# Two-layer transformer trunk with retention, softmax attention and gated convolutional feed-forward

A Trainium2 kernel in Tile, and a series of changes to it. Each change is traced through the code, then its result is given.

The kernel flattens both layers into a list of units, each of which multiplies two 128-row blocks of a weight matrix, 512 columns wide, with transposed activations held in SBUF. Weights arrive by DMA into `raw` slots, and ScalarE and VectorE split each into a high and a low F32R part in `prepare`, two units ahead of `multiply`, so that three partial products stand in for one float32 product. Accumulators and transposes share eight PSUM slots of tag `bank`. When a chunk's last unit is multiplied, its `done` function evacuates the accumulators, and `later` and `at_unit` place attention, retention and normalisation steps behind chosen units. The pools `attn` and `attnw` are open during attention and `ffn` and `ffnw` during the feed-forward part, while data dependences and slot releases supply the waits between engines.

## The inputs

The reference program's inputs, by name, type and shape:

~~~text
x: float32 [1, 256, 2048]
ln1_g: float32 [2, 2048]
w_in: float32 [2, 2048, 7168]
ret_norm_g: float32 [2, 4, 256]
q_norm_g: float32 [2, 128]
k_norm_g: float32 [2, 128]
w_out: float32 [2, 2048, 2048]
ln2_g: float32 [2, 2048]
w_gate: float32 [2, 2048, 5632]
w_up: float32 [2, 2048, 5632]
conv_w: float32 [2, 3, 5632]
conv_b: float32 [2, 5632]
w_down: float32 [2, 5632, 2048]
~~~

## The kernel

This version passes the check below.

~~~python
from contextlib import ExitStack
import numpy as np
import concourse.bass as bass
import concourse.tile as tile
from concourse import mybir
from concourse.masks import make_identity
from concourse._compat import with_exitstack
F32 = mybir.dt.float32
F32R = mybir.dt.float32r
AF = mybir.ActivationFunctionType
OP = mybir.AluOpType
AX = mybir.AxisListType
P = 128
S = 256
D = 2048
L = 2
KD = D // P
IN_COLS = 7168
RH, RDK = 4, 256
MH, MDH = 8, 128
FF = 5632
KF = FF // P
NC = 512
UK = 2
EPS = 1e-6
MASKED = -2.56e32
@with_exitstack
def trunk(ctx, tc, x, ln1_g, w_in, ret_norm_g, q_norm_g, k_norm_g, w_out, ln2_g,
          w_gate, w_up, conv_w, conv_b, w_down, decay, dneg, out):
    nc = tc.nc
    pe, act, dve, pool = nc.tensor, nc.scalar, nc.vector, nc.gpsimd
    xin = x[0].rearrange("(a p) d -> p a d", p=P)
    xout = out[0].rearrange("(a p) d -> p a d", p=P)
    const = ctx.enter_context(tc.tile_pool(name="const", bufs=1))
    wpool = ctx.enter_context(tc.tile_pool(name="wpool", bufs=3))
    tmp = ctx.enter_context(tc.tile_pool(name="tmp", bufs=2))
    psum = ctx.enter_context(tc.tile_pool(name="psum", bufs=8, space=bass.MemoryType.PSUM))
    ctx.enter_context(tc.manual_schedule())
    def bank():
        return psum.tile([P, 512], F32, tag="bank", name="bank")
    def f(ap):
        return ap.bitcast(F32)
    def split(hi, lo, src, scale=None):
        if scale is None:
            act.activation(hi, src, AF.Copy)
            dve.tensor_tensor(lo, src, f(hi), op=OP.subtract)
        else:
            act.activation(hi, src, AF.Copy, scale=scale)
            dve.scalar_tensor_tensor(lo, src, scale, f(hi), op0=OP.mult, op1=OP.subtract)
    def mm3(o, a_hi, a_lo, b_hi, b_lo, first, last, **kw):
        pe.matmul(o, a_hi, b_hi, start=first, stop=False, **kw)
        pe.matmul(o, a_hi, b_lo, start=False, stop=False, **kw)
        pe.matmul(o, a_lo, b_hi, start=False, stop=last, **kw)
    xs = const.tile([P, 2, D], F32, name="xs")
    ident = const.tile([P, P], F32, name="ident")
    make_identity(nc, ident)
    staging = tc.tile_pool(name="staging", bufs=1)
    stage = staging.__enter__().tile([P, 5, P], F32, name="stage")
    rows = [[], [], [], [], []]
    def put(t, ap):
        n = ap.shape[0]
        at = sum(r for r in rows[t])
        nc.gpsimd.dma_start(stage[at:at + n, t, :], ap)
        rows[t].append(n)
        return at
    nc.sync.dma_start(xs[:, :, 0:NC], xin[:, :, 0:NC])
    g1_at = put(0, ln1_g.rearrange("l (k p) -> (l k) p", p=P))
    g2_at = put(0, ln2_g.rearrange("l (k p) -> (l k) p", p=P))
    gr_at = put(0, ret_norm_g.rearrange("l h (k p) -> (l h k) p", p=P))
    gq_at = put(0, q_norm_g)
    gk_at = put(0, k_norm_g)
    for l in range(L):
        put(1 + 2 * l, conv_w[l, 0].rearrange("(k p) -> k p", p=P))
        put(1 + 2 * l, conv_w[l, 1].rearrange("(k p) -> k p", p=P))
        put(2 + 2 * l, conv_w[l, 2].rearrange("(k p) -> k p", p=P))
        put(2 + 2 * l, conv_b[l].rearrange("(k p) -> k p", p=P))
    par = const.tile([P, 5, P], F32, name="par")
    dn = const.tile([P, 384], F32, name="dn")
    nc.gpsimd.dma_start(dn, dneg)
    mhalf = const.tile([P, 8], F32, name="mhalf")
    pool.memset(mhalf, -0.5)
    ssx = const.tile([P, 2, 4], F32, name="ssx")
    junk = const.tile([P, NC], mybir.dt.bfloat16, name="junk")
    def params(ts):
        for t in ts:
            n = sum(rows[t])
            pt = bank()
            pe.transpose(pt[:, :n], stage[:n, t, :], ident[:n, :n])
            dve.tensor_copy(par[:, t, :n], pt[:, :n])
    def pcol(t, at):
        return par[:, t, at:at + 1]
    units = []
    slots = {}
    pre = {}
    now = [0]
    def later(n, fn, *a):
        slots.setdefault(now[0] + n, []).append((fn, a))
    def at_unit(i, fn, *a):
        slots.setdefault(i, []).append((fn, a))
    def chunk(w, col, kts, lhs, mode, done):
        box = {}
        n = len(kts)
        for u in range(0, n, UK):
            units.append((w, kts[u][0], col, lhs, [k for _, k in kts[u:u + UK]], mode,
                          box, u == 0, u + UK >= n, done))
    hT = {}
    yT = {}
    gT = {}
    def h_of(k):
        return hT[k // 4][:, k % 4]
    def y_of(k):
        return yT["t"][:, k]
    def g_of(k):
        return gT["t"][:, k]
    def finalize(c, l, which):
        add, last = fin_acc.pop("acc", None), l == L
        cs = slice(c * NC, (c + 1) * NC)
        if add is not None:
            for t in range(2):
                dve.tensor_tensor(xs[:, t, cs], add[t], xs[:, t, cs], op=OP.add)
                if last:
                    nc.sync.dma_start(xout[:, t, cs], xs[:, t, cs])
        if last:
            return
        for t in range(2):
            act.activation(junk, xs[:, t, cs], AF.Square, accum_out=ssx[:, t, c:c + 1])
    fin_acc = {}
    def transposed(c, l, which):
        hT[c] = const.tile([P, 4, 2, S], F32R, tag=f"h{c}", name=f"h{c}")
        cs = c * NC
        base = (g1_at if which == 1 else g2_at) + l * KD + 4 * c
        for b in range(2):
            pt = bank().rearrange("p (k t) -> p k t", k=2)
            for kk in range(2):
                k = 2 * b + kk
                for t in range(2):
                    pe.transpose(pt[:, kk, t * P:(t + 1) * P], xs[:, t, cs + k * P:cs + (k + 1) * P], ident)
            for kk in range(2):
                k = 2 * b + kk
                split(hT[c][:, k, 0], hT[c][:, k, 1], pt[:, kk], pcol(0, base + k))
    row = {}
    def row_factor():
        ms = tmp.tile([P, 2], F32, tag="ms", name="ms")
        dve.tensor_reduce(ms, ssx, axis=AX.X, op=OP.add)
        dve.tensor_scalar(ms, ms, 1.0 / D, EPS, op0=OP.mult, op1=OP.add)
        r = const.tile([P, 2], F32, tag="rstd", name="rstd", bufs=2)
        pool.tensor_tensor(r, ms, mhalf[:, :2], op=OP.pow)
        row["r"] = r
    def row_square():
        r2 = const.tile([P, 2], F32, tag="r2", name="r2", bufs=2)
        dve.tensor_tensor(r2, row["r"], row["r"], op=OP.mult)
        row["r2"] = r2
    def row_bcast():
        pt = bank()
        for t in range(2):
            pe.transpose(pt[:, t * P:(t + 1) * P], row["r"][:, t:t + 1].to_broadcast([P, P]), ident)
        rb = const.tile([P, S], F32, tag="rb", name="rb")
        dve.tensor_copy(rb, pt[:, :S])
        row["rb"] = rb
    def norm_tail(l, which):
        row_factor()
        if which == 1:
            later(2, row_square)
        else:
            later(3, row_bcast)
    def x_done(c, l, which):
        def fn(acc):
            fin_acc["acc"] = acc
            finalize(c, l, which)
            if l < L:
                later(1, transposed, c, l, which)
                if c == 3:
                    norm_tail(l, which)
        return fn
    A = {}
    def open_attention():
        st = ExitStack()
        A["stack"] = st
        A["p"] = st.enter_context(tc.tile_pool(name="attn", bufs=1))
        A["w"] = st.enter_context(tc.tile_pool(name="attnw", bufs=1))
        yT["t"] = A["p"].tile([P, KD, 2, S], F32R, tag="yT", name="yT")
        A["dec"] = A["p"].tile([P, RH, 384], F32, tag="dec", name="dec")
        nc.gpsimd.dma_start(A["dec"], decay.rearrange("p (h c) -> p h c", h=RH))
    def close_attention():
        A.pop("stack").close()
    def moba_qk(l, hc, which):
        def fn(acc):
            raw = A["p"].tile([P, 2, 4, P], F32, tag="raw", name="raw")
            ss = A["w"].tile([P, 2, 4], F32, tag="ss", name="ss", bufs=2)
            for t in range(2):
                act.activation(raw[:, t], acc[t].rearrange("p (h d) -> p h d", h=4), AF.Copy)
                sq = A["p"].tile([P, 4, P], F32, tag="sq", name="sq")
                pool.tensor_tensor(sq, raw[:, t], raw[:, t], op=OP.mult)
                dve.tensor_reduce(ss[:, t], sq, axis=AX.X, op=OP.add)
            def factor():
                r, r2 = row["r"], row["r2"]
                for t in range(2):
                    dve.tensor_scalar(ss[:, t], ss[:, t], r2[:, t:t + 1], 1.0 / MDH, op0=OP.mult, op1=OP.mult)
                dve.tensor_scalar(ss, ss, EPS, None, op0=OP.add)
                fac = A["w"].tile([P, 2, 4], F32, tag=f"fac{which}", name="fac")
                pool.tensor_tensor(fac.rearrange("p a b -> p (a b)"), ss.rearrange("p a b -> p (a b)"),
                                   mhalf, op=OP.pow)
                A[which, "fac"] = fac
            def scale():
                r = row["r"]
                fac = A[which, "fac"]
                for t in range(2):
                    if which == "q":
                        dve.tensor_scalar(fac[:, t], fac[:, t], r[:, t:t + 1], MDH ** -0.5, op0=OP.mult, op1=OP.mult)
                    else:
                        dve.tensor_scalar(fac[:, t], fac[:, t], r[:, t:t + 1], None, op0=OP.mult)
                        dve.tensor_tensor(raw[:, t], raw[:, t],
                                          fac[:, t, :, None].to_broadcast([P, 4, P]), op=OP.mult)
            def turn():
                T = A["p"].tile([P, 4, 2, S], F32R, tag=f"{which}T", name=f"{which}T")
                A[which, "T"] = T
                g = pcol(0, (gq_at if which == "q" else gk_at) + l)
                for b in range(2):
                    pt = bank().rearrange("p (k t) -> p k t", k=2)
                    for hh in range(2):
                        for t in range(2):
                            pe.transpose(pt[:, hh, t * P:(t + 1) * P], raw[:, t, 2 * b + hh], ident)
                    split(T[:, 2 * b:2 * b + 2, 0], T[:, 2 * b:2 * b + 2, 1], pt, g)
            later(1, factor)
            later(2, scale)
            later(3, turn)
        return fn
    def v_done(key):
        def fn(acc):
            v = A["p"].tile([P, 2, 2, NC], F32R, tag=key, name=key)
            A[key] = v
            for t in range(2):
                split(v[:, t, 0], v[:, t, 1], acc[t], row["r"][:, t:t + 1])
        return fn
    def moba_head(h):
        hh = h % 4
        q, k, v = A["q", "T"], A["k", "T"], A["mv"]
        fac = A["q", "fac"]
        st = {}
        def scores():
            sc = bank()
            for t in range(2):
                ts, ks = slice(t * P, (t + 1) * P), slice(0, (t + 1) * P)
                mm3(sc[:, t * P:t * P + (t + 1) * P], q[:, hh, 0, ts], q[:, hh, 1, ts],
                    k[:, hh, 0, ks], k[:, hh, 1, ks], True, True)
            bias = A["w"].tile([P, 384], F32, tag="bias", name="bias")
            pool.tensor_scalar(bias, dn, 2.0 ** -(h + 1), None, op0=OP.mult)
            lg = A["w"].tile([P, 384], F32, tag="lg", name="lg")
            pr = A["w"].tile([P, 384], F32, tag="pr", name="pr")
            nm = A["w"].tile([P, 2], F32, tag="nm", name="nm", bufs=2)
            sm = A["w"].tile([P, 2], F32, tag="sm", name="sm", bufs=2)
            cols = (slice(0, P), slice(P, 384))
            for t, c in enumerate(cols):
                dve.scalar_tensor_tensor(lg[:, c], sc[:, c], fac[:, t, hh:hh + 1], bias[:, c],
                                         op0=OP.mult, op1=OP.add)
                dve.tensor_reduce(nm[:, t:t + 1], lg[:, c], axis=AX.X, op=OP.max, negate=True)
                act.activation(pr[:, c], lg[:, c], AF.Exp, bias=nm[:, t:t + 1], accum_out=sm[:, t:t + 1])
            st.update(pr=pr, sm=sm, cols=cols)
        def probs():
            pr, sm = st["pr"], st["sm"]
            inv = A["w"].tile([P, 2], F32, tag="inv", name="inv", bufs=2)
            dve.reciprocal(inv, sm)
            for t, c in enumerate(st["cols"]):
                dve.tensor_scalar(pr[:, c], pr[:, c], inv[:, t:t + 1], None, op0=OP.mult)
        def turn():
            pt = bank()
            for b in range(3):
                src = (0, P, 2 * P)[b]
                pe.transpose(pt[:, b * P:(b + 1) * P], st["pr"][:, src:src + P], ident)
            T = A["w"].tile([P, 2, 384], F32R, tag="pT", name="pT")
            split(T[:, 0], T[:, 1], pt[:, :384])
            st["T"] = T
        def values():
            T = st["T"]
            o = bank()
            vs = slice(hh * P, (hh + 1) * P)
            mm3(o[:, 0:S], v[:, 0, 0, vs], v[:, 0, 1, vs], T[:, 0, 0:S], T[:, 1, 0:S], True, False)
            mm3(o[:, P:S], v[:, 1, 0, vs], v[:, 1, 1, vs], T[:, 0, S:384], T[:, 1, S:384], False, True)
            y = yT["t"]
            split(y[:, 8 + h, 0], y[:, 8 + h, 1], o[:, :S])
        scores()
        later(1, probs)
        later(2, turn)
        later(4, values)
    def ret_qk(key):
        def fn(acc):
            T = A["p"].tile([P, 4, 2, S], F32R, tag=key, name=key)
            A[key] = T
            for b in range(2):
                split(T[:, 2 * b:2 * b + 2, 0], T[:, 2 * b:2 * b + 2, 1],
                      acc[b].rearrange("p (k t) -> p k t", k=2))
        return fn
    def gate_done(acc):
        G = A["p"].tile([P, 2, NC], F32, tag="rg", name="rg")
        A["rg"] = G
        for t in range(2):
            act.activation(G[:, t], acc[t], AF.Silu, scale=row["r"][:, t:t + 1])
    R = {}
    def ret_scores(h):
        hh = h % 2
        q, k = A["rq"], A["rk"]
        sc = bank()
        for b, (sl, tl, o) in enumerate(((slice(0, P), slice(0, S), slice(0, S)),
                                         (slice(P, S), slice(P, S), slice(S, 384)))):
            for kt in range(2):
                i = 2 * hh + kt
                mm3(sc[:, o], k[:, i, 0, sl], k[:, i, 1, sl], q[:, i, 0, tl], q[:, i, 1, tl], kt == 0, kt == 1)
        s = A["w"].tile([P, 384], F32, tag="rs", name="rs")
        T = A["w"].tile([P, 2, 384], F32R, tag="rT", name="rT")
        for b, o in enumerate((slice(0, S), slice(S, 384))):
            dve.scalar_tensor_tensor(s[:, o], sc[:, o], row["r"][:, b:b + 1], A["dec"][:, h, o],
                                     op0=OP.mult, op1=OP.mult)
        split(T[:, 0], T[:, 1], s)
        R[h, "T"] = T
    def ret_values(h):
        hh = h % 2
        T, v = R[h, "T"], A["rv"]
        vs = slice(hh * S, (hh + 1) * S)
        y = bank().rearrange("p (t e) -> p t e", t=2)
        mm3(y[:, 0], T[:, 0, 0:P], T[:, 1, 0:P], v[:, 0, 0, vs], v[:, 0, 1, vs], True, True)
        mm3(y[:, 1], T[:, 0, P:S], T[:, 1, P:S], v[:, 0, 0, vs], v[:, 0, 1, vs], True, False)
        mm3(y[:, 1], T[:, 0, S:384], T[:, 1, S:384], v[:, 1, 0, vs], v[:, 1, 1, vs], False, True)
        ss = A["w"].tile([P, 2], F32, tag="rss", name="rss", bufs=2)
        for t in range(2):
            act.activation(junk[:, :S], y[:, t], AF.Square, accum_out=ss[:, t:t + 1])
        dve.tensor_tensor(ss, ss, row["r2"], op=OP.mult)
        dve.tensor_scalar(ss, ss, 1.0 / RDK, EPS, op0=OP.mult, op1=OP.add)
        fac = A["w"].tile([P, 2], F32, tag="rfac", name="rfac", bufs=2)
        pool.tensor_tensor(fac, ss, mhalf[:, :2], op=OP.pow)
        pool.tensor_tensor(fac, fac, row["r"], op=OP.mult)
        R[h, "y"], R[h, "fac"] = y, fac
    def ret_gate(h):
        hh = h % 2
        y, fac, G = R[h, "y"], R[h, "fac"], A["rg"]
        z = A["w"].tile([P, 2, S], F32, tag="z", name="z")
        for t in range(2):
            dve.scalar_tensor_tensor(z[:, t], y[:, t], fac[:, t:t + 1], G[:, t, hh * S:(hh + 1) * S],
                                     op0=OP.mult, op1=OP.mult)
        R[h, "z"] = z
    def ret_turn(l, h):
        z = R[h, "z"]
        pt = bank().rearrange("p (k t) -> p k t", k=2)
        y = yT["t"]
        for kk in range(2):
            for t in range(2):
                pe.transpose(pt[:, kk, t * P:(t + 1) * P], z[:, t, kk * P:(kk + 1) * P], ident)
        for kk in range(2):
            i = 2 * h + kk
            split(y[:, i, 0], y[:, i, 1], pt[:, kk], pcol(0, gr_at + 8 * l + i))
    FFN = {}
    def open_ffn():
        st = ExitStack()
        FFN["stack"] = st
        FFN["p"] = st.enter_context(tc.tile_pool(name="ffn", bufs=1))
        FFN["w"] = st.enter_context(tc.tile_pool(name="ffnw", bufs=2))
        gT["t"] = FFN["p"].tile([P, KF, 2, S], F32R, tag="gT", name="gT")
    def close_ffn():
        FFN.pop("stack").close()
    def ffn_gate(l, c):
        def fn(acc):
            w = FFN["w"]
            sr = w.tile([P, 4, S], F32, tag="sr", name="sr")
            FFN["sr"] = sr
            for i in range(4):
                ft = 4 * c + i
                u = w.tile([P, S], F32, tag="u", name="u")
                act.activation(u, acc[i][:, S:], AF.Copy)
                dve.tensor_tensor(u, acc[i][:, :S], u, op=OP.add)
                a = w.tile([P, S + 2], F32, tag="a", name="a")
                pool.memset(a[:, 0:2], 0.0)
                dve.tensor_tensor(a[:, 2:], u, row["rb"], op=OP.mult)
                cv = w.tile([P, S], F32, tag="cv", name="cv")
                act.activation(cv, a[:, 0:S], AF.Identity, scale=pcol(1 + 2 * l, ft), bias=pcol(2 + 2 * l, KF + ft))
                dve.scalar_tensor_tensor(cv, a[:, 1:S + 1], pcol(1 + 2 * l, KF + ft), cv, op0=OP.mult, op1=OP.add)
                dve.scalar_tensor_tensor(cv, a[:, 2:], pcol(2 + 2 * l, ft), cv, op0=OP.mult, op1=OP.add)
                act.activation(cv, cv, AF.Silu)
                pool.tensor_tensor(sr[:, i], cv, row["rb"], op=OP.mult)
        return fn
    def ffn_up(l, c):
        def fn(acc):
            w = FFN["w"]
            for i in range(4):
                ft = 4 * c + i
                u = w.tile([P, S], F32, tag="u", name="u")
                act.activation(u, acc[i][:, S:], AF.Copy)
                dve.tensor_tensor(u, acc[i][:, :S], u, op=OP.add)
                dve.tensor_tensor(u, u, FFN["sr"][:, i], op=OP.mult)
                split(gT["t"][:, ft, 0], gT["t"][:, ft, 1], u)
        return fn
    kd = [(k, k) for k in range(KD)]
    for l in range(L):
        b = len(units)
        pre[b] = pre.get(b, []) + [open_attention]
        W = w_in[l]
        U = KD // UK
        RQ, RK, RV, RG, MQ, MK, MV = (i * 1024 for i in range(7))
        for hc in range(2):
            o = hc * NC
            chunk(W, MQ + o, kd, h_of, "wm", moba_qk(l, hc, "q"))
            chunk(W, MK + o, kd, h_of, "wm", moba_qk(l, hc, "k"))
            chunk(W, MV + o, kd, h_of, "wm", v_done("mv"))
            chunk(W, RK + o, kd, h_of, "ws2", ret_qk("rk"))
            chunk(W, RQ + o, kd, h_of, "ws2", ret_qk("rq"))
            chunk(W, RV + o, kd, h_of, "wm", v_done("rv"))
            chunk(W, RG + o, kd, h_of, "wm", gate_done)
            for i in range(4):
                at_unit(b + (3 + 7 * hc) * U + 2 + 6 * i, moba_head, 4 * hc + i)
            e = b + (6 + 7 * hc) * U
            for i in range(2):
                h = 2 * hc + i
                at_unit(e + 1 + 3 * i, ret_scores, h)
                at_unit(e + 3 + 3 * i, ret_values, h)
                at_unit(e + 8 + 2 * i, ret_gate, h)
                at_unit(e + 9 + 2 * i, ret_turn, l, h)
        ky = [(k, k) for k in (*range(8, 12), *range(0, 4), *range(12, 16), *range(4, 8))]
        W = w_out[l]
        parts = []
        for c in range(2):
            n0 = len(units)
            chunk(W, c * NC, ky, y_of, "wm", x_done(c, l, 2))
            parts.append(units[n0:])
            del units[n0:]
        units += parts[0][:6] + parts[1][:6] + parts[0][6:] + parts[1][6:]
        for c in (2, 3):
            chunk(W, c * NC, ky, y_of, "wm", x_done(c, l, 2))
        b = len(units)
        pre[b] = pre.get(b, []) + [close_attention, open_ffn]
        for c in range(FF // NC):
            chunk(w_gate[l], c * NC, kd, h_of, "ws4", ffn_gate(l, c))
            chunk(w_up[l], c * NC, kd, h_of, "ws4", ffn_up(l, c))
        kf = [(k, k) for k in range(KF)]
        for c in range(4):
            chunk(w_down[l], c * NC, kf, g_of, "wm", x_done(c, l + 1, 1))
        b = len(units)
        pre[b] = pre.get(b, []) + [close_ffn]
    raws, parts = {}, {}
    def load(i):
        w, k, col = units[i][:3]
        raws[i] = wpool.tile([P, UK, NC], F32, tag="raw", name="wraw", bufs=4)
        nc.sync.dma_start(raws[i], w[k * P:(k + UK) * P, col:col + NC].rearrange("(k p) n -> p k n", p=P))
    def prepare(i):
        hi = wpool.tile([P, UK, NC], F32R, tag="whi", name="whi")
        lo = wpool.tile([P, UK, NC], F32R, tag="wlo", name="wlo")
        split(hi, lo, raws.pop(i))
        parts[i] = hi, lo
    def multiply(i):
        _, _, _, lhs, keys, mode, box, first, last, done = units[i]
        hi, lo = parts.pop(i)
        if first:
            box["acc"] = [bank() for _ in range(4 if mode == "ws4" else 2)]
        acc = box["acc"]
        for j, key in enumerate(keys):
            a = lhs(key)
            st, sp = first and j == 0, last and j == UK - 1
            if mode == "wm":
                for t in range(2):
                    ts = slice(t * P, (t + 1) * P)
                    mm3(acc[t], a[:, 0, ts], a[:, 1, ts], hi[:, j], lo[:, j], st, sp)
                continue
            for c in range(4):
                cs = slice(c * P, (c + 1) * P)
                if mode == "ws4":
                    pe.matmul(acc[c], hi[:, j, cs], a, start=st, stop=False)
                    pe.matmul(acc[c][:, :S], lo[:, j, cs], a[:, 0], start=False, stop=sp)
                else:
                    o = acc[c // 2][:, (c % 2) * S:(c % 2 + 1) * S]
                    pe.matmul(o, hi[:, j, cs], a[:, 0], start=st and c % 2 == 0, stop=False, skip_group_check=True)
                    pe.matmul(o, hi[:, j, cs], a[:, 1], start=False, stop=False, skip_group_check=True)
                    pe.matmul(o, lo[:, j, cs], a[:, 0], start=False, stop=sp, skip_group_check=True)
        if last:
            done(acc)
    n = len(units)
    loaded = 0
    def load_to(i):
        nonlocal loaded
        while loaded < min(n, i):
            load(loaded)
            loaded += 1
    for c in range(1, 4):
        load_to(c)
        nc.sync.dma_start(xs[:, :, c * NC:(c + 1) * NC], xin[:, :, c * NC:(c + 1) * NC])
    params(range(5))
    staging.__exit__(None, None, None)
    prepare(0)
    for c in range(4):
        finalize(c, 0, 1)
        transposed(c, 0, 1)
        if c < 2:
            prepare(c + 1)
    prepared = 3
    norm_tail(0, 1)
    for i in range(n):
        now[0] = i
        for fn in pre.get(i, []):
            fn()
        load_to(i + 4)
        while prepared < min(n, i + 3):
            prepare(prepared)
            prepared += 1
        multiply(i)
        for fn, a in slots.pop(i, []):
            fn(*a)
    for fn in pre.get(n, []):
        fn()
    assert not slots, sorted(slots)
def _decay():
    gamma = np.float32(1.0) - np.float32(2.0) ** (np.float32(-5.0) - np.arange(RH, dtype=np.float32))
    log_g = np.log(gamma.astype(np.float32)).astype(np.float32)
    s = np.arange(P, dtype=np.float32)[:, None]
    diff = np.concatenate([np.arange(S, dtype=np.float32)[None] - s,
                           np.arange(P, S, dtype=np.float32)[None] - (s + P)], axis=1)
    d = np.exp(log_g[None, :, None] * np.maximum(diff, 0)[:, None, :]).astype(np.float32)
    d = np.where(diff[:, None, :] >= 0, d, np.float32(0)) * np.float32(RDK ** -0.5)
    return d.reshape(P, RH * 384).astype(np.float32)
def _dneg():
    t = np.arange(P, dtype=np.float32)[:, None]
    dist = np.concatenate([t - np.arange(P, dtype=np.float32)[None],
                           t + P - np.arange(S, dtype=np.float32)[None]], axis=1)
    return np.where(dist >= 0, -dist, np.float32(MASKED)).astype(np.float32)
_INS = ["x", "ln1_g", "w_in", "ret_norm_g", "q_norm_g", "k_norm_g", "w_out", "ln2_g",
        "w_gate", "w_up", "conv_w", "conv_b", "w_down"]
_OUTS = [((1, S, D), "float32")]
def kernel(**inputs):
    import concourse.bacc as _bacc
    from concourse.bass_utils import run_bass_kernel_spmd as _run
    nc = _bacc.Bacc("TRN2", target_bir_lowering=False, num_devices=1)
    arrays, args = {}, []
    given = {name: np.ascontiguousarray(inputs[name]) for name in _INS}
    given["decay"] = _decay()
    given["dneg"] = _dneg()
    for name, a in given.items():
        arrays[f"in_{name}_dram"] = a
        args.append(nc.dram_tensor(f"in_{name}_dram", a.shape, mybir.dt.from_np(a.dtype), kind="ExternalInput").ap())
    for i, (shape, dtype) in enumerate(_OUTS):
        args.append(nc.dram_tensor(f"out_{i}_dram", shape, mybir.dt.from_np(np.dtype(dtype)), kind="ExternalOutput").ap())
    with tile.TileContext(nc) as tc:
        trunk(tc, *args)
    r = _run(nc, [arrays], core_ids=[0])
    return r.results[0]["out_0_dram"]
~~~

## The check

Each version is built for the chip and then run in the instruction-level simulator with its race detector on. The run must end, and the outputs must be finite and agree with the reference within bounds. A version can fail by a data race (a PSUM bank conflict among them), a semaphore race, a deadlock, NaN or inf, wrong values, a read of memory that it has not written, or a refusal by the build. The simulator fills memory that was never written with NaN and refuses most reads of bytes that still belong to an earlier tile. Tile gives a tile its slot at its first write; tiles of one tag take their slots in the order in which the code first writes them, while other ready work may be reordered; a deadlock over slots is found when the kernel is built.

## Change 1, to the kernel above

~~~diff
--- before.py
+++ after.py
@@ -361,31 +361,54 @@
             w = FFN["w"]
             sr = w.tile([P, 4, S], F32, tag="sr", name="sr")
             FFN["sr"] = sr
-            for i in range(4):
+            def tile_of(i):
                 ft = 4 * c + i
-                u = w.tile([P, S], F32, tag="u", name="u")
+                u = w.tile([P, S], F32, tag="u", name="u", bufs=3)
+                a = w.tile([P, S + 2], F32, tag="a", name="a", bufs=4)
+                cv = w.tile([P, S], F32, tag="cv", name="cv", bufs=4)
                 act.activation(u, acc[i][:, S:], AF.Copy)
-                dve.tensor_tensor(u, acc[i][:, :S], u, op=OP.add)
-                a = w.tile([P, S + 2], F32, tag="a", name="a")
                 pool.memset(a[:, 0:2], 0.0)
-                dve.tensor_tensor(a[:, 2:], u, row["rb"], op=OP.mult)
-                cv = w.tile([P, S], F32, tag="cv", name="cv")
-                act.activation(cv, a[:, 0:S], AF.Identity, scale=pcol(1 + 2 * l, ft), bias=pcol(2 + 2 * l, KF + ft))
-                dve.scalar_tensor_tensor(cv, a[:, 1:S + 1], pcol(1 + 2 * l, KF + ft), cv, op0=OP.mult, op1=OP.add)
-                dve.scalar_tensor_tensor(cv, a[:, 2:], pcol(2 + 2 * l, ft), cv, op0=OP.mult, op1=OP.add)
-                act.activation(cv, cv, AF.Silu)
-                pool.tensor_tensor(sr[:, i], cv, row["rb"], op=OP.mult)
+                def joined():
+                    dve.tensor_tensor(u, acc[i][:, :S], u, op=OP.add)
+                    dve.tensor_tensor(a[:, 2:], u, row["rb"], op=OP.mult)
+                def tap0():
+                    act.activation(cv, a[:, 0:S], AF.Identity, scale=pcol(1 + 2 * l, ft), bias=pcol(2 + 2 * l, KF + ft))
+                def taps():
+                    dve.scalar_tensor_tensor(cv, a[:, 1:S + 1], pcol(1 + 2 * l, KF + ft), cv, op0=OP.mult, op1=OP.add)
+                    dve.scalar_tensor_tensor(cv, a[:, 2:], pcol(2 + 2 * l, ft), cv, op0=OP.mult, op1=OP.add)
+                def silu():
+                    act.activation(cv, cv, AF.Silu)
+                    pool.tensor_tensor(sr[:, i], cv, row["rb"], op=OP.mult)
+                later(1, joined)
+                later(2, tap0)
+                later(3, taps)
+                later(4, silu)
+            tile_of(0)
+            for i in range(1, 4):
+                later(i, tile_of, i)
         return fn
     def ffn_up(l, c):
         def fn(acc):
             w = FFN["w"]
-            for i in range(4):
+            sr = FFN["sr"]
+            def tile_of(i):
                 ft = 4 * c + i
-                u = w.tile([P, S], F32, tag="u", name="u")
+                g = gT["t"][:, ft]
+                u = w.tile([P, S], F32, tag="u2", name="u2", bufs=4)
                 act.activation(u, acc[i][:, S:], AF.Copy)
-                dve.tensor_tensor(u, acc[i][:, :S], u, op=OP.add)
-                dve.tensor_tensor(u, u, FFN["sr"][:, i], op=OP.mult)
-                split(gT["t"][:, ft, 0], gT["t"][:, ft, 1], u)
+                def joined():
+                    dve.tensor_tensor(u, acc[i][:, :S], u, op=OP.add)
+                    dve.tensor_tensor(u, u, sr[:, i], op=OP.mult)
+                def high():
+                    act.activation(g[:, 0], u, AF.Copy)
+                def low():
+                    dve.tensor_tensor(g[:, 1], u, f(g[:, 0]), op=OP.subtract)
+                later(1, joined)
+                later(2, high)
+                later(3, low)
+            tile_of(0)
+            for i in range(1, 4):
+                later(i, tile_of, i)
         return fn
     kd = [(k, k) for k in range(KD)]
     for l in range(L):
~~~

The change splits the per-tile work of `ffn_gate` and `ffn_up` into steps deferred over later units with `later`, and gives `u`, `a`, `cv` and `u2` their own slot counts. Two things are to be checked: whether every `acc[i]` is read before a later chunk needs its PSUM slot, and whether the `ffn` and `ffnw` tiles fit in SBUF beside `const`, `tmp` and `wpool`.

A `ws4` chunk has eight units and four banks. When it ends at unit i, `tile_of(j)` runs at i + j and copies `acc[j][:, S:]`, and `joined` at i + j + 1 makes the last read of that bank. The final read is issued at i + 4. The next chunk starts at i + 1 in the other four of the eight slots, and the chunk that needs these slots starts at i + 9. Every read precedes in the code the write that waits for it. The same holds for the three slots of `u`, whose fourth tile is written at i + 3, after the first `joined` at i + 1, while `a`, `cv` and `u2` have a slot for each of a chunk's four tiles. The last `silu` falls at i + 7, before the up chunk's first `joined` at i + 9 reads `sr`.

Per partition, `const` takes 56,000 bytes, `wpool` 40,960 and `tmp` 64. `gT` takes 44·2·256·4 = 90,112. In `ffnw`, `sr` takes 2·4,096, `u` 3·1,024, `a` 4·1,056 after rounding to 32 bytes, and `cv` and `u2` 4·1,024 each, together 23,680. The sum is 210,816 bytes of the about 208 KiB that the Trainium skill's page "SBUF — State Buffer" gives as usable, so all pools fit.

Verdict: it passes the check.

Result: the version passed the check.

## Change 2, to the kernel above

~~~diff
--- before.py
+++ after.py
@@ -177,7 +177,7 @@
         st = ExitStack()
         A["stack"] = st
         A["p"] = st.enter_context(tc.tile_pool(name="attn", bufs=1))
-        A["w"] = st.enter_context(tc.tile_pool(name="attnw", bufs=1))
+        A["w"] = st.enter_context(tc.tile_pool(name="attnw", bufs=2))
         yT["t"] = A["p"].tile([P, KD, 2, S], F32R, tag="yT", name="yT")
         A["dec"] = A["p"].tile([P, RH, 384], F32, tag="dec", name="dec")
         nc.gpsimd.dma_start(A["dec"], decay.rearrange("p (h c) -> p h c", h=RH))
~~~

The change raises the default slot count of the `attnw` pool from one to two, which applies to every tag there without its own `bufs`. Two things are to be checked: whether the tiles kept in `A`, `R` and `st` hold their contents until their last readers, and whether `attnw` and `attn` fit in SBUF beside `const`, `tmp` and `wpool`.

`moba_head` runs every six units: `scores` writes `pr` at unit u, `turn` reads it at u + 2, and `values` reads `pT` at u + 4. `ret_scores` writes `rT` at e + 1 and `ret_values` reads it at e + 3, ahead of the next head's write at e + 4. These readers already precede the next writer with one slot, and a second slot only adds room. The contents hold.

For the space, `attnw` now doubles its large tags. `bias`, `lg`, `pr` and `rs` take 2·1,536 bytes each, `pT` and `rT` 2·3,072 each, and `z` 2·2,048, which is 28,672. Eight small tags at 2·32 add 512, giving 29,184 bytes per partition.

Open beside it are `const` with 56,000, `wpool` with 40,960, `tmp` with 64 and `attn` with 98,304, together 195,328. The Trainium skill's page "SBUF — State Buffer" leaves about 208 KiB usable. About 17,500 bytes remain for 29,184, so `attnw` cannot be placed.

Verdict: the build refuses it.

Result: the version was refused by the build.

~~~text
ValueError: Not enough space for pool "attnw" with 28.5 kb per partition, max_allocated=0 in MemoryType.SB. There was 17.09375 kb per partition left
  Pool allocated at kernel.py:180
  line 537, in kernel: trunk(tc, *args)
~~~

## Change 3, to the kernel above

~~~diff
--- before.py
+++ after.py
@@ -80,7 +80,7 @@
     mhalf = const.tile([P, 8], F32, name="mhalf")
     pool.memset(mhalf, -0.5)
     ssx = const.tile([P, 2, 4], F32, name="ssx")
-    junk = const.tile([P, NC], mybir.dt.bfloat16, name="junk")
+    junk = const.tile([P, NC], F32, name="junk")
     def params(ts):
         for t in ts:
             n = sum(rows[t])
@@ -177,7 +177,7 @@
         st = ExitStack()
         A["stack"] = st
         A["p"] = st.enter_context(tc.tile_pool(name="attn", bufs=1))
-        A["w"] = st.enter_context(tc.tile_pool(name="attnw", bufs=1))
+        A["w"] = st.enter_context(tc.tile_pool(name="attnw", bufs=2))
         yT["t"] = A["p"].tile([P, KD, 2, S], F32R, tag="yT", name="yT")
         A["dec"] = A["p"].tile([P, RH, 384], F32, tag="dec", name="dec")
         nc.gpsimd.dma_start(A["dec"], decay.rearrange("p (h c) -> p h c", h=RH))
@@ -186,14 +186,14 @@
     def moba_qk(l, hc, which):
         def fn(acc):
             raw = A["p"].tile([P, 2, 4, P], F32, tag="raw", name="raw")
-            ss = A["w"].tile([P, 2, 4], F32, tag="ss", name="ss", bufs=2)
+            sq = A["p"].tile([P, 2, 4, P], F32, tag="sq", name="sq")
+            ss = A["w"].tile([P, 2, 4], F32, tag="ss", name="ss")
             for t in range(2):
                 act.activation(raw[:, t], acc[t].rearrange("p (h d) -> p h d", h=4), AF.Copy)
-                sq = A["p"].tile([P, 4, P], F32, tag="sq", name="sq")
-                pool.tensor_tensor(sq, raw[:, t], raw[:, t], op=OP.mult)
-                dve.tensor_reduce(ss[:, t], sq, axis=AX.X, op=OP.add)
+                pool.tensor_tensor(sq[:, t], raw[:, t], raw[:, t], op=OP.mult)
             def factor():
                 r, r2 = row["r"], row["r2"]
+                dve.tensor_reduce(ss, sq, axis=AX.X, op=OP.add)
                 for t in range(2):
                     dve.tensor_scalar(ss[:, t], ss[:, t], r2[:, t:t + 1], 1.0 / MDH, op0=OP.mult, op1=OP.mult)
                 dve.tensor_scalar(ss, ss, EPS, None, op0=OP.add)
@@ -247,8 +247,8 @@
             pool.tensor_scalar(bias, dn, 2.0 ** -(h + 1), None, op0=OP.mult)
             lg = A["w"].tile([P, 384], F32, tag="lg", name="lg")
             pr = A["w"].tile([P, 384], F32, tag="pr", name="pr")
-            nm = A["w"].tile([P, 2], F32, tag="nm", name="nm", bufs=2)
-            sm = A["w"].tile([P, 2], F32, tag="sm", name="sm", bufs=2)
+            nm = A["w"].tile([P, 2], F32, tag="nm", name="nm")
+            sm = A["w"].tile([P, 2], F32, tag="sm", name="sm")
             cols = (slice(0, P), slice(P, 384))
             for t, c in enumerate(cols):
                 dve.scalar_tensor_tensor(lg[:, c], sc[:, c], fac[:, t, hh:hh + 1], bias[:, c],
@@ -258,7 +258,7 @@
             st.update(pr=pr, sm=sm, cols=cols)
         def probs():
             pr, sm = st["pr"], st["sm"]
-            inv = A["w"].tile([P, 2], F32, tag="inv", name="inv", bufs=2)
+            inv = A["w"].tile([P, 2], F32, tag="inv", name="inv")
             dve.reciprocal(inv, sm)
             for t, c in enumerate(st["cols"]):
                 dve.tensor_scalar(pr[:, c], pr[:, c], inv[:, t:t + 1], None, op0=OP.mult)
@@ -406,12 +406,14 @@
             for i in range(4):
                 at_unit(b + (3 + 7 * hc) * U + 2 + 6 * i, moba_head, 4 * hc + i)
             e = b + (6 + 7 * hc) * U
-            for i in range(2):
-                h = 2 * hc + i
-                at_unit(e + 1 + 3 * i, ret_scores, h)
-                at_unit(e + 3 + 3 * i, ret_values, h)
-                at_unit(e + 8 + 2 * i, ret_gate, h)
-                at_unit(e + 9 + 2 * i, ret_turn, l, h)
+            at_unit(e + 1, ret_scores, 2 * hc)
+            at_unit(e + 2, ret_scores, 2 * hc + 1)
+            at_unit(e + 4, ret_values, 2 * hc)
+            at_unit(e + 5, ret_values, 2 * hc + 1)
+            at_unit(e + 8, ret_gate, 2 * hc)
+            at_unit(e + 8, ret_gate, 2 * hc + 1)
+            at_unit(e + 10, ret_turn, l, 2 * hc)
+            at_unit(e + 10, ret_turn, l, 2 * hc + 1)
         ky = [(k, k) for k in (*range(8, 12), *range(0, 4), *range(12, 16), *range(4, 8))]
         W = w_out[l]
         parts = []
~~~

The change makes `junk` F32, gives `attnw` two slots by default, reduces a two-part `sq` in `factor`, and reschedules the retention steps so that two heads overlap. Two things are to be checked: whether the enlarged `attnw`, `sq` and `junk` fit in SBUF during attention, and whether both heads' `rT`, `rfac` and `z` stay intact until `ret_values`, `ret_gate` and `ret_turn` read them.

The pools open during attention are `const`, `wpool`, `tmp`, `attn` and `attnw`. With `junk` at 512·4 bytes, `const` takes 57,024 bytes per partition; `wpool` takes 40,960 and `tmp` 64. `sq` grows from 2,048 to 4,096, so `attn` takes 100,352. Together they take 198,400 of the about 212,800 usable bytes (about 208 KiB), which leaves about 14,400.

With two slots per tag, `attnw` needs 4·3,072 for `bias`, `lg`, `pr` and `rs`, 2·6,144 for `pT` and `rT`, 4,096 for `z`, and 8·64 for the small tags. That is 29,184 bytes, at least twice the space left.

The two heads write `rT` at e + 1 and e + 2 and read it at e + 4 and e + 5. They write `rfac` at e + 4 and e + 5 and read it at e + 8, and they hold `z` from e + 8 to e + 10. Two slots per tag serve two heads, so the overlap is sound, but the pool that should supply those slots does not fit and the kernel cannot be built.

Verdict: the build refuses it.

Result: the version was refused by the build.

~~~text
ValueError: Not enough space for pool "attnw" with 28.5 kb per partition, max_allocated=0 in MemoryType.SB. There was 14.09375 kb per partition left
  Pool allocated at kernel.py:180
  line 539, in kernel: trunk(tc, *args)
~~~

## Change 4, to the kernel above

~~~diff
--- before.py
+++ after.py
@@ -186,14 +186,14 @@
     def moba_qk(l, hc, which):
         def fn(acc):
             raw = A["p"].tile([P, 2, 4, P], F32, tag="raw", name="raw")
-            ss = A["w"].tile([P, 2, 4], F32, tag="ss", name="ss", bufs=2)
+            sq = A["p"].tile([P, 2, 4, P], F32, tag="sq", name="sq")
+            ss = A["w"].tile([P, 2, 4], F32, tag="ss", name="ss")
             for t in range(2):
                 act.activation(raw[:, t], acc[t].rearrange("p (h d) -> p h d", h=4), AF.Copy)
-                sq = A["p"].tile([P, 4, P], F32, tag="sq", name="sq")
-                pool.tensor_tensor(sq, raw[:, t], raw[:, t], op=OP.mult)
-                dve.tensor_reduce(ss[:, t], sq, axis=AX.X, op=OP.add)
+                pool.tensor_tensor(sq[:, t], raw[:, t], raw[:, t], op=OP.mult)
             def factor():
                 r, r2 = row["r"], row["r2"]
+                dve.tensor_reduce(ss, sq, axis=AX.X, op=OP.add)
                 for t in range(2):
                     dve.tensor_scalar(ss[:, t], ss[:, t], r2[:, t:t + 1], 1.0 / MDH, op0=OP.mult, op1=OP.mult)
                 dve.tensor_scalar(ss, ss, EPS, None, op0=OP.add)
~~~

The change makes `sq` one tile for both row halves, moves its reduction into `factor`, and lets `ss` take the single default slot of `attnw`. Two things are to be checked: whether `factor` finishes with one projection's `sq` and `ss` before the next projection needs their slots, and whether the larger `sq` fits in SBUF beside the other attention-phase tiles.

The q chunk covers units b to b + 7 and the k chunk b + 8 to b + 15. At b + 7 GPSIMD writes both halves of q's `sq`. `factor` at b + 8 issues `dve.tensor_reduce(ss, sq, axis=AX.X, op=OP.add)`, the only reader of `sq`, and then the `pow` that last reads `ss`. The k projection first writes `sq` at b + 15 and `ss` in its own `factor` at b + 16. For the second half of the heads, q's writes come at b + 63 and b + 64. Each single slot is therefore released by instructions that the code issues before its next writer.

For the space, `sq` takes 2·4·128·4 = 4,096 bytes per partition and raises `attn` to 100,352. `const` takes 56,000, `wpool` 40,960 and `tmp` 64. `attnw` takes 14,336 for `bias`, `lg`, `pr`, `rs`, `pT`, `rT` and `z`, and 416 for its small tags, among them 32 for `ss`. The sum is 212,128, within the about 212,800 usable bytes (about 208 KiB).

Verdict: it passes the check.

Result: the version passed the check.

## Change 5, to the kernel above

~~~diff
--- before.py
+++ after.py
@@ -247,8 +247,8 @@
             pool.tensor_scalar(bias, dn, 2.0 ** -(h + 1), None, op0=OP.mult)
             lg = A["w"].tile([P, 384], F32, tag="lg", name="lg")
             pr = A["w"].tile([P, 384], F32, tag="pr", name="pr")
-            nm = A["w"].tile([P, 2], F32, tag="nm", name="nm", bufs=2)
-            sm = A["w"].tile([P, 2], F32, tag="sm", name="sm", bufs=2)
+            nm = A["w"].tile([P, 2], F32, tag="nm", name="nm")
+            sm = A["w"].tile([P, 2], F32, tag="sm", name="sm")
             cols = (slice(0, P), slice(P, 384))
             for t, c in enumerate(cols):
                 dve.scalar_tensor_tensor(lg[:, c], sc[:, c], fac[:, t, hh:hh + 1], bias[:, c],
@@ -258,7 +258,7 @@
             st.update(pr=pr, sm=sm, cols=cols)
         def probs():
             pr, sm = st["pr"], st["sm"]
-            inv = A["w"].tile([P, 2], F32, tag="inv", name="inv", bufs=2)
+            inv = A["w"].tile([P, 2], F32, tag="inv", name="inv")
             dve.reciprocal(inv, sm)
             for t, c in enumerate(st["cols"]):
                 dve.tensor_scalar(pr[:, c], pr[:, c], inv[:, t:t + 1], None, op0=OP.mult)
~~~

The change drops `bufs=2` from `nm`, `sm` and `inv`, so each takes the single default slot of `attnw`. Two things are to be checked: whether `probs` of one head reads `sm` before `scores` of the next head first writes its own, and whether the last reads of `nm` and `inv` come before the next head's first writes of those tags.

Within a group of four, heads start at `b + (3 + 7 * hc) * U + 2 + 6 * i`, six units apart. For a head at unit u, `scores` fills both columns of `sm` through `accum_out=sm[:, t:t + 1]`. `probs` follows at u + 1 and reads it in `dve.reciprocal(inv, sm)`, the only reader. The next head's `Exp` first writes `sm` at u + 6. The read stands five units ahead of that write in the code, so the write waits only for work already issued.

`nm` is written by `tensor_reduce` and read by the `Exp` directly after it, both inside `scores` at u. The next head's first `tensor_reduce` into `nm` comes at u + 6, after those two activations in the code. `inv` is written at u + 1 and read by the two `dve.tensor_scalar` instructions of the same `probs`, and the next `reciprocal` comes at u + 7. Each tag has one live tile at a time, so one slot is enough and no wait turns back on itself.

Verdict: it passes the check.

Result: the version passed the check.

## Change 6, to the kernel above

~~~diff
--- before.py
+++ after.py
@@ -80,7 +80,7 @@
     mhalf = const.tile([P, 8], F32, name="mhalf")
     pool.memset(mhalf, -0.5)
     ssx = const.tile([P, 2, 4], F32, name="ssx")
-    junk = const.tile([P, NC], mybir.dt.bfloat16, name="junk")
+    junk = const.tile([P, NC], F32, name="junk")
     def params(ts):
         for t in ts:
             n = sum(rows[t])
@@ -177,7 +177,7 @@
         st = ExitStack()
         A["stack"] = st
         A["p"] = st.enter_context(tc.tile_pool(name="attn", bufs=1))
-        A["w"] = st.enter_context(tc.tile_pool(name="attnw", bufs=1))
+        A["w"] = st.enter_context(tc.tile_pool(name="attnw", bufs=2))
         yT["t"] = A["p"].tile([P, KD, 2, S], F32R, tag="yT", name="yT")
         A["dec"] = A["p"].tile([P, RH, 384], F32, tag="dec", name="dec")
         nc.gpsimd.dma_start(A["dec"], decay.rearrange("p (h c) -> p h c", h=RH))
~~~

The change turns `junk` from bfloat16 into F32 and raises the default slot count of `attnw` from one to two. Two things are to be checked: whether the sums that `finalize` and `ret_values` take through `accum_out` are independent of what `junk` holds, and whether `attnw` and `junk` fit in SBUF together with `attn`, `const`, `tmp` and `wpool`.

`finalize` passes `accum_out=ssx[:, t, c:c + 1]` and `ret_values` passes `accum_out=ss[:, t:t + 1]`. The factors are then computed from `ssx` in `row_factor` and from `ss` in `ret_values`. The Trainium skill's page "ScalarE activation tables: per-element evaluation and per-set limits" says that the accumulator output adds the float32 results along the free dimension. The width at which the squares land in `junk` does not enter these sums, so this place holds.

For the space, `junk` grows from 512·2 to 512·4 bytes per partition, which brings `const` to 57,024. `wpool` takes 40,960, `tmp` 64 and `attn` 98,304. The total is 196,352 of the about 212,800 usable bytes (about 208 KiB), and about 16,500 remain.

At two slots, `attnw` holds 4·3,072 for `bias`, `lg`, `pr` and `rs`, 2·6,144 for `pT` and `rT`, 4,096 for `z`, and 512 for eight small tags. These 29,184 bytes exceed the space left by about 12,700, so `attnw` has no place.

Verdict: the build refuses it.

Result: the version was refused by the build.

~~~text
ValueError: Not enough space for pool "attnw" with 28.5 kb per partition, max_allocated=0 in MemoryType.SB. There was 16.09375 kb per partition left
  Pool allocated at kernel.py:180
  line 537, in kernel: trunk(tc, *args)
~~~
